# A change to a kernel

A Trainium2 kernel in raw Bass. Each change is traced through the code before it is run; then its result is given, and at the end why.

## The inputs

From the reference program:

~~~python
D_MODEL = 1024
BATCH = 1
SEQ = 2048
DEPTH = 1
D_MIX = D_MODEL
D_ATTN = D_MIX // 2
D_POOL = D_MIX - D_ATTN
HEAD_DIM = 64
N_Q_HEADS = D_ATTN // HEAD_DIM
N_KV_HEADS = 2
Q_PER_KV = N_Q_HEADS // N_KV_HEADS
D_KV = N_KV_HEADS * HEAD_DIM
WINDOW = 128
BLOCK = 128
N_BUCKETS = 32
MAX_DISTANCE = 128
POOL_WINDOWS = (2, 4, 8, 16)
N_POOL_GROUPS = len(POOL_WINDOWS)
POOL_GROUP = D_POOL // N_POOL_GROUPS
D_IN = 2 * D_ATTN + 2 * D_KV + 2 * D_POOL
EPS = 1e-6
NEG = -1e30
D_A = D_MODEL
D_B = D_MODEL
D_MIX_2 = D_A + D_B
N_GROUPS_A = 8
N_HEADS_B = 8
HEAD_DIM_B = D_B // N_HEADS_B
CHUNK = 128
SHORT_CONV = 3
FILTER_EMB = 33
FILTER_HIDDEN = 64
DECAY_TARGET = 1e-2
FAST_DECAY_PCT = 0.3
SLOW_DECAY_PCT = 1.5
D_IN_2 = 4 * D_A + 3 * D_B
_drawn_inputs = setup_inputs
def setup_inputs(seed=0):
    out = dict(first_inputs(seed))
    for name, value in second_inputs(seed + 1).items():
        if name != "x":
            out[name + "_2"] = value
    return out
def setup_inputs(seed=0):
    import zlib
    import numpy as np
    out = dict(_drawn_inputs(seed))
    spreads = {}
    factors = {'attn_sink': 8.0,
     'conv_b_2': 200.0,
     'filt_w1_2': 179.26,
     'filt_b1_2': 200.0,
     'filt_freq1_2': 200.0,
     'filt_w2_2': 168.854,
     'filt_b2_2': 200.0,
     'filt_freq2_2': 200.0,
     'filt_w3_2': 164.152,
     'filt_b3_2': 200.0,
     'filt_freq3_2': 200.0,
     'filt_w_out_2': 157.571,
     'sgu_norm_w_2': 11.095,
     'sgu_norm_b_2': 27.904,
     'sgu_b_2': 5.165,
     'conv_w_2': 2.972,
     'hyena_skip_2': 3.103}
    for name, (base, spread) in spreads.items():
        noise = np.random.default_rng([zlib.crc32(name.encode()), seed]).standard_normal(out[name].shape)
        drawn = base * np.exp(spread * noise) if base else spread * noise
        out[name] = __import__('jax').numpy.asarray(drawn.astype(out[name].dtype))
    for name, factor in factors.items():
        out[name] = (out[name] * factor).astype(out[name].dtype)
    return out
~~~

## The kernel

This version passes the check below. Parts that the changes do not touch are left out, as marked.

~~~python
import math
from contextlib import ExitStack
import concourse.bass as bass
import numpy as np
from concourse import mybir
F32 = mybir.dt.float32
F32R = mybir.dt.float32r
ALU = mybir.AluOpType
ACT = mybir.ActivationFunctionType
AX_X = mybir.AxisListType.X
P = 128
D = 1024
S = 2048
KD = D // P
# ... lines 15 to 45 left out
def filter_row(eng, dst, src, rows, r, loaded):
    k, n = (0, 0) if r == 0 else ((r + 2) // 3, (r + 2) % 3)
    for half in range(2):
        row = bass.AP(src.tensor, (n * rows + k) * S + 1024 * half, [[0, HID], [1, 1024]])
        eng.dma_start(dst[HID * half:HID * half + HID], row).then_inc(loaded, 16)
# ... lines 51 to 104 left out
def first_block(nc, ctx, A, M, WOH, WOL, FH, FL, PS, kept, x1_d, h1_d, h2_d, wv_d):
# ... lines 106 to 253 left out
    def first_sync(sp, ahead_of_last, behind_mix, behind_stores):
        xt = A["x"].rearrange("o (i p) d -> p (o i) d", p=P)
        def tokens(c):
            chunk = slice(X_CHUNKS[c], X_CHUNKS[c + 1])
# ... lines 258 to 275 left out
        for half in range(2):
            p = slice(HID * half, HID * half + HID)
            sp.dma_start(W1[p, 0], A["filt_w1_2"]).then_inc(const_in, 16)
            sp.dma_start(VEC[p], A["filt_vec"]).then_inc(const_in, 16)
        for j, (kind, g, e0) in enumerate(tiles1):
            if j == 0:
                continue
            if 5 <= j < 9:
                h = slice((j - 5) * REL_HEADS, (j - 4) * REL_HEADS)
# ... lines 285 to 340 left out
        for half in range(2):
            p = slice(HID * half, HID * half + HID)
# ... lines 343 to 366 left out
    def first_scalar(s, ahead_of_scale, ahead_of_square, behind_square):
# ... lines 368 to 429 left out
        def features_high(i):
            s.wait_ge(attn_done, 2 * i + 2)
            s.wait_ge(pt_in[i % 2], 16 * (i // 2 + 1))
            if i >= 2:
                s.wait_ge(mix_done, i - 1)
            s.activation(FH[:, i % 2, 0:4], GA[:, :, P * i:P * i + P], ACT.Copy).then_inc(fh_done, 1)
            s.activation(FH[:, i % 2, 4:8], FL[:, i % 2, 4:8].bitcast(F32), ACT.Copy).then_inc(fh_done, 1)
# ... lines 437 to 444 left out
        for st, (n, g) in enumerate(STEPS):
# ... lines 446 to 457 left out
            if st == len(STEPS) - 2:
                s.wait_ge(wo_in, 16 * KD)
                s.wait_ge(scores_done, len(STEPS))
                features_high(0)
                weights_high(0)
        weights_high(1)
        features_high(1)
        for k in range(2, KD):
            weights_high(k)
        for i in range(NT):
# ... lines 468 to 474 left out
            if i + 2 < NT:
                features_high(i + 2)
# ... lines 477 to 495 left out
    def first_vector(v, ahead_of_last):
# ... lines 497 to 613 left out
        def features_low(i):
            v.wait_ge(fh_done, 2 * i + 2)
            v.tensor_tensor(FL[:, i % 2, 0:4], GA[:, :, P * i:P * i + P], FH[:, i % 2, 0:4].bitcast(F32), ALU.subtract)
            v.tensor_tensor(FL[:, i % 2, 4:8], FL[:, i % 2, 4:8].bitcast(F32), FH[:, i % 2, 4:8].bitcast(F32),
                            ALU.subtract).then_inc(fl_done, 1)
        gate(len(STEPS) - 2)
        features_low(0)
# ... lines 621 to 623 left out
        features_low(1)
# ... lines 625 to 630 left out
        for i in range(NT):
# ... lines 632 to 645 left out
            if i + 2 < NT:
                features_low(i + 2)
# ... lines 648 to 834 left out
CH = 256
NCH = D // CH
CC_WORDS = 2 * CH + 32
class Kept:
    def __init__(self, ctx, nc):
# ... lines 840 to 846 left out
        self.ya_stored = [sem("ya_stored%d" % i) for i in range(2)]
        self.y_in = [sem("y_in%d" % i) for i in range(2)]
# ... lines 849 to 852 left out
        self.yh_done = sem("yh_done")
        self.yl_done = sem("yl_done")
EARLY_OPS = 39
def first_layer(v, link, x, vec, bufs, first, last):
# ... lines 857 to 875 left out
    def pair_sum(s_, e, n, part, t, tmp):
        stt(s_, n, -part, t, MUL, ADD)
# ... lines 878 to 880 left out
        stt(tmp, n, -part, tmp, MUL, SUB)
# ... lines 882 to 984 left out
def second_inputs(nc, A, PS, first, first_ctx, CC, HP, kept, h1_d, h2_d, vn_d, bi_d, u_d, gx_d, yb_d, wv_d):
    with ExitStack() as outer:
# ... lines 987 to 1011 left out
        WR = region(6144, 2, 1024)
# ... lines 1013 to 1033 left out
        def row_load(eng, r):
            if r >= 4:
                eng.wait_ge(row_used, r - 3)
            filter_row(eng, ROWS[r % 4], h1_d, HID, r, row_in[r % 4])
# ... lines 1038 to 1063 left out
        def weight_load(eng, w):
            e0 = tiles[weights[w]][2]
            eng.dma_start(WR[:, w % 2].rearrange("p (k e) -> p k e", e=P), wv2[:, :, e0:e0 + P]).then_inc(wr_in[w % 2], 16)
        with ExitStack() as ctx:
# ... lines 1068 to 1087 left out
            def values_sync(sp):
# ... lines 1089 to 1106 left out
                def filter_constants():
                    for half in range(2):
                        p = slice(HID * half, HID * half + HID)
# ... lines 1110 to 1172 left out
            def values_scalar(s_, ahead_of_last):
# ... lines 1174 to 1183 left out
                def features_high(i):
                    s_.wait_ge(hh_in[i % 4], 16 * (i // 4 + 1))
                    if i == 4:
                        s_.wait_ge(first.h1_done, 1)
                    elif i == 8:
                        s_.wait_ge(first.h1_stored, 32)
                        s_.wait_ge(first.hs_transposed, NT)
                    elif i == 12:
                        s_.wait_ge(first.ht_stored, 16 * NT)
                    s_.activation(HX[:, high_at(i)], raw(i), ACT.Copy).then_inc(high_done, 1)
                def ahead_of_scale():
                    values_high(0)
                    features_high(0)
                    features_high(1)
                def ahead_of_square():
                    values_high(1)
                def behind_square():
                    values_high(2)
                    features_high(2)
                    values_high(3)
                    features_high(3)
                first.scalar(s_, ahead_of_scale, ahead_of_square, behind_square)
                features_high(4)
                for s in range(STEPS):
                    if s + 5 < NT:
                        features_high(s + 5)
# ... lines 1210 to 1220 left out
            def values_vector(v, ahead_of_last):
# ... lines 1222 to 1231 left out
                def features_low(i):
                    v.wait_ge(high_done, i + 1)
                    v.tensor_tensor(HX[:, low_at(i)], raw(i), HX[:, high_at(i)].bitcast(F32), ALU.subtract).then_inc(low_done, 1)
                def first_split():
                    values_low(0)
                    features_low(0)
                    features_low(1)
                    values_low(1)
                    values_low(2)
                    features_low(2)
                    values_low(3)
                    features_low(3)
                first.vector(v, first_split)
                for s in range(STEPS):
# ... lines 1246 to 1270 left out
                    if s + 4 < NT:
                        features_low(s + 4)
# ... lines 1273 to 1348 left out
        with ExitStack() as ctx:
# ... lines 1350 to 1383 left out
            def low_ready(eng, w):
                if w < 2:
                    eng.wait_ge(wl_done, NV + w + 1)
                else:
                    eng.wait_ge(low_added, 16 * (w - 1))
# ... lines 1389 to 1392 left out
            def _(sp):
# ... lines 1394 to 1407 left out
                for j, (kind, n, _) in enumerate(tiles):
                    if kind == "u":
                        sp.wait_ge(sgu_done, n + 1)
                        sp.dma_start(yb_d[n], AB[n % 2]).then_inc(yb_stored[n % 2], 16)
# ... lines 1412 to 1449 left out
            def _(s):
# ... lines 1451 to 1460 left out
                for j, (kind, n, _) in enumerate(tiles):
# ... lines 1462 to 1483 left out
                    elif (kind, n) == LAST_TILE:
                        w = CW[:, 8 * CONV.index(kind) + n]
                        s.wait_ge(gx_stored, 16 * (n + 1))
                        for half in range(2):
                            s.wait_ge(last_half_done, half + 1)
                            part = slice(1024 * half, 1024 * half + 1024)
                            s.activation(AB[0][:, part], ps[:, part], ACT.Identity, bias=w[:, 3:4], scale=w[:, 1:2]).then_inc(last_evac, 1)
# ... lines 1491 to 1592 left out
            def _(t):
# ... lines 1594 to 1604 left out
                for j, (kind, n, _) in enumerate(tiles):
# ... lines 1606 to 1615 left out
                    elif kind == "third":
                        t.wait_ge(h2_done, 1)
                        for side in range(2):
                            for c in range(NTC):
                                p = slice(HID * (c // 2), HID * (c // 2) + HID)
# ... lines 1621 to 1646 left out
def reduce_angle(link, v, x, out, tmp):
    link(v.tensor_scalar(tmp, x, float(np.float32(0.5 / math.pi)), MAGIC, ALU.mult, ALU.add))
    link(v.tensor_scalar(tmp, tmp, MAGIC, None, ALU.subtract))
    for i, part in enumerate(TWO_PI):
        dst = out if i == len(TWO_PI) - 1 else x
        link(v.scalar_tensor_tensor(out=dst, in0=tmp, scalar=-part, in1=x, op0=ALU.mult, op1=ALU.add))
# ... lines 1653 to 1657 left out
def long_convolution(nc, A, CC, HP, KX, M, PS, kept, L, gx_d, u_d, ya_d, yb_d):
    with ExitStack() as ctx:
# ... lines 1660 to 1687 left out
        LAST = 2 * NCH - 1
        GX_LAST = region_of(HP, 0, 2, S // 2)
        YR, WR, GP = late_regions(KX)
# ... lines 1691 to 1706 left out
        def lag_of(cc):
            return 2 if cc == NCH - 1 else 1
# ... lines 1709 to 1746 left out
        gx_last_in = sem("gx_last_in")
        gx_used = sem("gx_used")
        skipped = sem("skipped")
        ya_done = sem("ya_done")
        ya_stored = kept.ya_stored
        block = ctx.enter_context(nc.Block())
        @block.sync
        def _(sp):
            def chunk_constants(cc):
                c0 = CH * cc
                if cc >= 2:
                    sp.wait_ge(k_weighted, 16 * (cc - 1))
                for d in range(2):
                    sp.dma_start(WOC[cc % 2][HID * d:HID * d + HID],
                                 A["filt_w_out_2"][:, D * d + c0:D * d + c0 + CH]).then_inc(chunk_in[cc % 2], 16)
            def channels_in(ug):
                if ug:
                    sp.wait_ge(utr_done, 4 * ug)
                sp.dma_start(UIN, u_d[ug]).then_inc(uin_in, 16)
            def gate_in(ug):
                if ug == LAST:
                    sp.wait_ge(utr_done, 4 * LAST + 4)
                elif ug:
                    sp.wait_ge(ya_stored[(ug - 1) % 2], 16 * ((ug + 1) // 2))
                sp.dma_start(gated(ug), u_d[ug]).then_inc(gu_last_in if ug == LAST else gu_in, 16)
            def gate_half(n):
                ug, half = n // 2, n % 2
                if ug == LAST:
                    sp.wait_ge(kgen_done, 16 * NCH)
                elif n >= 2:
                    sp.wait_ge(gx_used, n - 1)
                sp.dma_start(gate_part(n), gx_d[ug][:, 1024 * half:1024 * half + 1024]).then_inc(gx_last_in if ug == LAST else gx_in[half], 16)
            def gated_out(ug):
                sp.wait_ge(ya_done, ug + 1)
                sp.dma_start(ya_d[ug], gated(ug)).then_inc(ya_stored[ug % 2], 16)
            sp.wait_ge(kept.u_stored, 128)
            channels_in(0)
            for dst, name in ((AF, "c_fwd"), (AFU.rearrange("p a b -> p (a b)"), "c_fwd_u"), (AI, "c_inv"),
                              (SKIP, "hyena_skip_2"), (IDENT, "c_ident")):
                sp.dma_start(dst, A[name]).then_inc(const2_in, 16)
            sp.dma_start(M[:, 0:8192], A["c_fft"]).then_inc(fc_in, 16)
            chunk_constants(1)
            channels_in(1)
            sp.wait_ge(kept.gx_stored, 128)
            for cc in range(NCH):
                gate_in(2 * cc)
                gate_half(4 * cc)
                gate_half(4 * cc + 1)
                if cc + 1 < NCH:
                    if cc + 2 < NCH:
                        chunk_constants(cc + 2)
                    channels_in(2 * cc + 2)
                    channels_in(2 * cc + 3)
                    gate_half(4 * cc + 2)
                    gated_out(2 * cc)
                    gate_in(2 * cc + 1)
                    gate_half(4 * cc + 3)
                    gated_out(2 * cc + 1)
            gate_in(LAST)
            gate_half(2 * LAST)
            gate_half(2 * LAST + 1)
# ... lines 1808 to 1819 stand in the diff
            gated_out(LAST - 1)
            gated_out(LAST)
            for n in range(7, 9):
                sp.wait_ge(kept.wl_done, n - W_SLOTS + 1)
                late_weights(sp, A, WR, n, kept.wo_in)
            sp.wait_ge(ya_stored[0], 16 * NCH)
        @block.gpsimd
        def _(g):
            def absolute_added(kq):
                if kq < 16 or kq % 16 == 0:
                    return
                g.wait_ge(kabs_done, kq + 1)
                if sums_before(kq):
                    g.wait_ge(kabs_summed, 16 * sums_before(kq))
                g.dma_start(KSUM, KABS[kq % 2], accum_op=ALU.add).then_inc(kabs_summed, 16)
            for kq in range(16, 16 * NCH):
                g.wait_ge(k_weighted, kq - 3)
                g.dma_start(DEC[kq % 4], A["c_decay"][kq - 16]).then_inc(decay_in[kq % 4], 16)
                absolute_added(kq - 4)
            for kq in range(16 * NCH - 4, 16 * NCH):
                absolute_added(kq)
        @block.scalar
        def _(s):
            def decays(kq):
                if kq == 0:
                    s.wait_ge(kept.first_in, 64)
                if kq >= 4:
                    s.wait_ge(k_weighted, kq - 3)
                for x in range(2):
                    s.activation(DEC[kq % 4][:, CH * x:CH * x + CH], DELTA, ACT.Exp,
                                 scale=TNEG[:, 2 * kq + x:2 * kq + x + 1]).then_inc(decay_done, 1)
            def absolute(kq):
                cc, j = kq // 16, kq % 16
                s.wait_ge(k_weighted, kq + 1)
                out = KB[cc % 2][:, 512 * j:512 * j + 512]
                if j == 0:
                    if cc:
                        s.wait_ge(l1_done, cc)
                    s.activation(KSUM, out, ACT.Abs).then_inc(kabs_done, 1)
                else:
                    if cc == 0 and j > 2:
                        s.wait_ge(kabs_added, j - 2)
                    elif cc and j <= 2:
                        s.wait_ge(kabs_added, 15)
                        if cc > 1:
                            s.wait_ge(kabs_summed, 16 * 15 * (cc - 1))
                    elif cc:
                        s.wait_ge(kabs_summed, 16 * (sums_before(kq) - 1))
                    s.activation(KABS[j % 2], out, ACT.Abs).then_inc(kabs_done, 1)
            def inputs_out(ug):
                for q in range(4):
                    n = 4 * ug + q
                    s.wait_ge(utr_done, n + 1)
                    if q == 0 and ug:
                        s.wait_ge(au_done, 8 * ug)
                    s.activation(UIP[:, 2 * q:2 * q + 2], PS[:, q % 2, :].rearrange("p (a y c) -> p a y c", a=2, y=2),
                                 ACT.Copy).then_inc(ui_done, 1)
            def skip(ug):
                if ug == LAST:
                    s.wait_ge(gu_last_in, 16)
                else:
                    s.wait_ge(gu_in, 16 * (ug + 1))
                s.activation(gated(ug), gated(ug), ACT.Copy, scale=SKIP[:, ug:ug + 1]).then_inc(skipped, 1)
            def inverse_out(n):
                s.wait_ge(inv_done, n + 1)
                s.activation(UTB[:, n % 16], PS[:, 6, :].rearrange("p (y c) -> p y c", y=2), ACT.Copy).then_inc(z_done, 1)
            decays(0)
            for kq in range(16):
                if kq < 15:
                    decays(kq + 1)
                absolute(kq)
            s.wait_ge(const2_in, 16 * 5)
            inputs_out(0)
            inputs_out(1)
            for cc in range(NCH):
                for p in range(16):
                    n = 16 * cc + p
                    bank, ks = banks_of(n)[0], KS[:, p % 3]
                    s.wait_ge(kf_done, n + 1)
                    if n >= 3:
                        s.wait_ge(pm_done, n - 2)
                    for to in range(2):
                        s.activation(ks[HID * to:HID * to + HID, 0], PS[0:HID, bank, :], ACT.Copy).then_inc(ks_done, 1)
                    for to in range(2):
                        s.activation(ks[HID * to:HID * to + HID, 1], PS[HID:P, bank, :], ACT.Copy,
                                     scale=1.0 - 2.0 * to).then_inc(ks_done, 1)
                    if p == 0:
                        s.wait_ge(ks_done, ks_count(n) - 1)
                        s.activation(ks[0:1, 1, 0:CH], PS[HID:HID + 1, bank, 0:CH], ACT.Copy, scale=-1.0).then_inc(ks_done, 1)
                    if p >= lag_of(cc):
                        inverse_out(n - lag_of(cc))
                    if p:
                        if cc + 1 < NCH:
# ... lines 1913 to 1919 stand in the diff
                    weights_high(s, kept, L, 0)
                    weights_high(s, kept, L, 1)
                    inverse_out(16 * cc + 15)
                    s.wait_ge(pm_done, 64)
                    weights_high(s, kept, L, 2)
                    skip(2 * cc)
                    weights_high(s, kept, L, 3)
                    skip(2 * cc + 1)
                    for n in range(4, W_EARLY):
                        weights_high(s, kept, L, n)
                    continue
                absolute(16 * cc + 31)
                for n in range(16 * cc + 16 - lag_of(cc), 16 * cc + 16):
                    inverse_out(n)
                skip(2 * cc)
                inputs_out(2 * cc + 2)
                inputs_out(2 * cc + 3)
                skip(2 * cc + 1)
        @block.vector
        def _(v):
            v.memset(ONES, 1.0).then_inc(ones_set, 1)
            def weighted(kq):
                cc, j = kq // 16, kq % 16
                v.wait_ge(kgen_done, kq + 1)
                if cc:
                    v.wait_ge(decay_in[kq % 4], 16 * ((kq - 16) // 4 + 1))
                else:
                    v.wait_ge(decay_done, 2 * kq + 2)
                if j == 0 and cc >= 2:
                    v.wait_ge(ia_done, 8 * (cc - 1))
                out = KB[cc % 2][:, 512 * j:512 * j + 512]
                v.tensor_tensor(out.rearrange("p (c x) -> p x c", x=2), PS[:, sample_bank(kq), :].rearrange("p (x c) -> p x c", x=2),
                                DEC[kq % 4].rearrange("p (x c) -> p x c", x=2), ALU.mult).then_inc(k_weighted, 1)
            def summed(kq):
                j = kq
                if j:
                    v.wait_ge(kabs_done, kq + 1)
                    if j > 1:
                        v.wait_ge(kabs_added, j - 1)
                    v.tensor_tensor(KSUM, KSUM, KABS[j % 2], ALU.add).then_inc(kabs_added, 1)
            def filter_turned(cc, groups):
                for g in groups:
                    n = 16 * cc + g
                    if g == 0:
                        v.wait_ge(kabs_done, 16 * cc + 16)
                    v.wait_ge(ak_done, n + 1)
                    v.transpose(KTC[cc % 2][:, 16 * g:16 * g + 16], PS[:, n % 4, :]).then_inc(kt_done, 1)
            def inputs_turned(ug):
                ct = ug % 2
                for g in range(4):
                    n = 4 * ug + g
                    v.wait_ge(au_done, 2 * n + 2)
                    if g == 0 and ct == 0 and ug:
                        v.wait_ge(it_done, 2 * ug)
                    v.transpose(UTC[:, P * ct + 32 * g:P * ct + 32 * g + 32],
                                PS[:, 2 * (g % 2):2 * (g % 2) + 2, :].rearrange("p x (c i) -> p c x i", i=16)).then_inc(ut_done, 1)
            def outputs_turned(ug, halves=(0, 1)):
                cc, ct = ug // 2, ug % 2
                v.wait_ge(z_done, 16 * cc + 16)
                for h in halves:
                    c = P * ct + 64 * h
                    v.transpose(KTC[cc % 2][:, c:c + 64], UTC[:, c:c + 64]).then_inc(it_done, 1)
            def norm(cc):
                v.wait_ge(l1_done, cc + 1)
                for ct in range(2):
                    v.tensor_scalar(RL[:, cc % 2, ct:ct + 1], PS[:, 6 + ct, 0:1], 1e-6, None, ALU.add).then_inc(l1_read, 1)
                v.wait_ge(l1_read, 2 * cc + 2)
                v.reciprocal(RL[:, cc % 2], RL[:, cc % 2]).then_inc(rl_done, 1)
            def gate(ug):
                cc = ug // 2
                v.wait_ge(rl_done, cc + 1)
                v.wait_ge(skipped, ug + 1)
                gu = gated(ug).rearrange("p (m i) -> p i m", i=32)
                for q in range(4):
                    v.wait_ge(ia_done, 4 * ug + q + 1)
                    v.scalar_tensor_tensor(out=gu[:, 8 * q:8 * q + 8], in0=PS[:, 4 + q, :].rearrange("p (i m) -> p i m", m=64),
                                           scalar=RL[:, cc % 2, ug % 2:ug % 2 + 1], in1=gu[:, 8 * q:8 * q + 8],
                                           op0=ALU.mult, op1=ALU.add).then_inc(yc_done, 1)
            def gate_product(ug):
                v.wait_ge(yc_done, 4 * ug + 4)
                for half in range(2):
                    if ug == LAST:
                        v.wait_ge(gx_last_in, 32)
                    else:
                        v.wait_ge(gx_in[half], 16 * (ug + 1))
                    part = gated(ug)[:, 1024 * half:1024 * half + 1024]
                    ins = v.tensor_tensor(part, part, gate_part(2 * ug + half), ALU.mult).then_inc(gx_used, 1)
                v.wait_ge(gx_used, 2 * ug + 2)
                v.sem_inc(ya_done, 1)
            for kq in range(16):
                weighted(kq)
                if kq > 1:
                    summed(kq - 2)
            filter_turned(0, range(0, 1))
            summed(14)
            filter_turned(0, range(1, 2))
            summed(15)
            filter_turned(0, range(2, 16))
            norm(0)
            inputs_turned(0)
            inputs_turned(1)
            for cc in range(NCH):
                for p in range(16):
                    n = 16 * cc + p
                    u, ks = PS[:, banks_of(n)[1], :], KS[:, p % 3]
                    v.wait_ge(uf_done, n + 1)
                    v.wait_ge(ks_done, ks_count(n))
                    if n:
                        v.wait_ge(y_done, n)
                    v.tensor_tensor(PM[:, 0], u, ks[:, 0], ALU.mult)
                    v.tensor_tensor(PM[0:HID, 1], u[HID:P], ks[0:HID, 1], ALU.mult)
                    v.tensor_tensor(PM[HID:P, 1], u[0:HID], ks[HID:P, 1], ALU.mult).then_inc(pm_done, 1)
                    v.wait_ge(pm_done, n + 1)
                    v.tensor_tensor(UTB[:, p], PM[:, 0].rearrange("p (y c) -> p y c", y=2),
                                    PM[:, 1].rearrange("p (y c) -> p y c", y=2), ALU.subtract).then_inc(y_done, 1)
# ... lines 2035 to 2041 stand in the diff
                    outputs_turned(2 * cc)
                    weights_low(v, kept, L, 2)
                    outputs_turned(2 * cc + 1)
                    weights_low(v, kept, L, 3)
                    gate(2 * cc)
                    gate_product(2 * cc)
                    gate(2 * cc + 1)
                    gate_product(2 * cc + 1)
                    for n in range(4, W_EARLY):
                        weights_low(v, kept, L, n)
                    continue
                if cc + 1 < NCH:
                    filter_turned(cc + 1, range(0, 6))
                    outputs_turned(2 * cc, (0,))
                    filter_turned(cc + 1, range(6, 11))
                    outputs_turned(2 * cc, (1,))
                    filter_turned(cc + 1, range(11, 16))
                    norm(cc + 1)
                outputs_turned(2 * cc + 1)
                gate(2 * cc)
                if cc + 1 < NCH:
                    inputs_turned(2 * cc + 2)
                gate_product(2 * cc)
                if cc + 1 < NCH:
                    inputs_turned(2 * cc + 3)
                gate(2 * cc + 1)
                gate_product(2 * cc + 1)
        @block.tensor
        def _(t):
            h3 = H3.rearrange("p (m i) -> p i m", i=32)
            u16 = UIN.rearrange("p (k i) -> p i k", i=16)
            def generate(kq):
                cc, j = kq // 16, kq % 16
                if j == 0:
                    if cc:
                        t.wait_ge(chunk_in[cc % 2], 32 * ((cc + 1) // 2))
                    else:
                        t.wait_ge(kept.first_in, 64)
                if kq >= 16:
                    t.wait_ge(k_weighted, kq)
                elif kq >= 2:
                    t.wait_ge(k_weighted, kq - 1)
                if j == 0 and cc >= 2:
                    t.wait_ge(yc_done, 8 * (cc - 1))
                if j == 0 and cc:
                    t.wait_ge(l1_read, 2 * cc)
                for x in range(2):
                    for d in range(2):
                        p = slice(HID * d, HID * d + HID)
                        ins = t.matmul(PS[p, sample_bank(kq), CH * x:CH * x + CH], h3[p, 2 * j + x], WOC[cc % 2][p],
                                       start=True, stop=True)
                ins.then_inc(kgen_done, 1)
            def filter_first(cc):
                t.wait_ge(k_weighted, 16 * cc + 16)
                if cc:
                    t.wait_ge(pm_done, 16 * cc)
                for g in range(16):
                    n = 16 * cc + g
                    if g >= 4:
                        t.wait_ge(kt_done, n - 3)
# ... lines 2102 to 2152 left out
            def second_stage(cc):
# ... lines 2154 to 2166 left out
                for p in range(16):
# ... lines 2168 to 2172 left out
                    if cc + 1 < NCH:
                        generate(n + 16)
                for n in range(16 * cc + 16 - lag_of(cc), 16 * cc + 16):
                    inverse(n)
            def inverse_first(ug):
                cc, ct = ug // 2, ug % 2
                t.wait_ge(it_done, 2 * ug + 2)
                t.wait_ge(z_done, 16 * cc + 16)
                t.wait_ge(l1_read, 2 * cc + (4 if cc + 1 < NCH else 2))
                it = KTB[cc % 2]
                for q in range(4):
                    if ct:
                        t.wait_ge(yc_done, 4 * ug - 3 + q)
                    for x in range(8):
                        i = 8 * q + x
                        ins = t.matmul(PS[:, 4 + q, HID * x:HID * x + HID], it[:, i // 2, i % 2, P * ct:P * ct + P], AI,
                                       start=True, stop=True)
                    ins.then_inc(ia_done, 1)
            for kq in range(16):
                generate(kq)
            t.wait_ge(const2_in, 16 * 5)
            filter_first(0)
            inputs_turn(0)
            inputs_first(0)
            inputs_turn(1)
            inputs_first(1)
            t.wait_ge(fc_in, 16)
            for cc in range(NCH):
                second_stage(cc)
                if cc + 1 == NCH:
                    t.wait_ge(pm_done, 64)
                    first_products(t, kept, L, PS, 0)
                    first_products(t, kept, L, PS, 1)
                    inverse_first(2 * cc)
                    first_products(t, kept, L, PS, 2)
                    inverse_first(2 * cc + 1)
                    for n in range(3, W_EARLY - 1):
                        first_products(t, kept, L, PS, n)
                    continue
                if cc + 1 < NCH:
                    filter_first(cc + 1)
                    inputs_turn(2 * cc + 2)
                inverse_first(2 * cc)
                if cc + 1 < NCH:
                    inputs_first(2 * cc + 2)
                    inputs_turn(2 * cc + 3)
                inverse_first(2 * cc + 1)
                if cc + 1 < NCH:
                    inputs_first(2 * cc + 3)
KY = 2 * KD
W_SLOTS = 3
W_ORDER = list(range(KD, KY)) + list(range(KD))
W_EARLY = 6
ROWS_BEHIND = 3
W_AT = ([2048 * n for n in range(10)] + [25600 + 2048 * n for n in range(4)] + [38912, None])
YH_AT, YL_AT = (34816, 36864), (21504, 23552)
class Late:
    def __init__(self, nc, KX):
        at = [(w, w + 1024) if w is not None else (33792, 20480) for w in W_AT]
        self.WH = [placed(nc, "WH_%d" % n, h, [D], F32R) if h else on_top(nc, "WH_%d" % n, [D], F32R) for n, (h, _) in enumerate(at)]
        self.WL = [placed(nc, "WL_%d" % n, l, [D], F32R) for n, (_, l) in enumerate(at)]
        self.YH = [placed(nc, "YH_%d" % i, YH_AT[i], [KY, P], F32R) for i in range(2)]
        self.YL = [placed(nc, "YL_%d" % i, YL_AT[i], [KY, P], F32R) for i in range(2)]
# ... lines 2236 to 2250 stand in the diff
    s.activation(L.WH[n][:, :], L.WR[:, n % W_SLOTS], ACT.Copy).then_inc(kept.wh_done, 1)
# ... lines 2252 to 2257 stand in the diff
    wh, wl = (w[n][:, TC * half:TC * half + TC] for w in (L.WH, L.WL))
    dst = PS[:, 2 * (i % 4) + half, :]
    t.matmul(dst, yh, wh, start=(n == 0), stop=False)
    t.matmul(dst, yl, wh, start=False, stop=False)
    return t.matmul(dst, yh, wl, start=False, stop=(n == KY - 1))
# ... lines 2263 to 2274 stand in the diff
    return region_of(KX, 0, 2, KY, P), region_of(KX, 2 * KY * P, W_SLOTS, D), region_of(KX, 2 * KY * P + W_SLOTS * D, D)
def output(nc, A, HP, PS, kept, L, x1_d, ya_d, yb_d, out, o_stored):
    with ExitStack() as ctx:
        def sem(name):
            return ctx.enter_context(nc.semaphore(name))
        def sbuf(name, shape, dtype):
            return ctx.enter_context(nc.sbuf_tensor(name, [P] + shape, dtype))
        YR, WR, GP = L.YR, L.WR, L.GP
        X1, JUNK = WR[:, 0:2], WR[:, 2]
        O = region_of(HP, 0, 2, D)
        SSQ, NEGH = placed(nc, "SSQ", 41984, [NT], F32), placed(nc, "NEGH", 41984 + NT, [1], F32)
        wo_in, y_in = kept.wo_in, kept.y_in
        wl_done, yh_done, yl_done = kept.wl_done, kept.yh_done, kept.yl_done
        x1_in = [sem("x1_in%d" % i) for i in range(2)]
        mm_done = sem("mm4_done")
        ssq_done = sem("ssq4_done")
        pool_step = sem("pool4_step")
        rstd_done = sem("rstd4_done")
        scaled = sem("scaled4")
        o_done = sem("o_done")
        block = ctx.enter_context(nc.Block())
# ... lines 2296 to 2307 stand in the diff
            for i in (2, 3):
                features(i)
            sp.wait_ge(wl_done, KY)
            for i in range(NT + 1):
                b = i % 2
                if i < NT:
                    if i >= 2:
                        sp.wait_ge(o_done, i - 1)
# ... lines 2316 to 2322 stand in the diff
            for b in range(2):
                sp.wait_ge(o_stored[b], 16 * NT // 2)
        @block.gpsimd
        def _(g):
            g.memset(NEGH[:], -0.5).then_inc(pool_step, 1)
            for i in range(NT):
                g.wait_ge(ssq_done, i + 1)
                g.tensor_scalar(SSQ[:, i:i + 1], SSQ[:, i:i + 1], 1.0 / D, EPS, ALU.mult, ALU.add).then_inc(pool_step, 1)
                g.wait_ge(pool_step, i + 2)
                g.tensor_tensor(SSQ[:, i:i + 1], SSQ[:, i:i + 1], NEGH[:], ALU.pow).then_inc(rstd_done, 1)
# ... lines 2333 to 2345 stand in the diff
                s.wait_ge(mm_done, i + 1)
                if i + 2 < NT:
                    tile_high(i + 2)
                if i:
                    s.wait_ge(ssq_done, i)
                ps = PS[:, 2 * (i % 4):2 * (i % 4) + 2, :].rearrange("p a b -> p (a b)")
                s.activation(JUNK, ps, ACT.Square, accum_out=SSQ[:, i:i + 1]).then_inc(ssq_done, 1)
# ... lines 2353 to 2364 stand in the diff
                b = i % 2
                ps = PS[:, 2 * (i % 4):2 * (i % 4) + 2, :].rearrange("p a b -> p (a b)")
                if i + 2 < NT:
                    tile_low(i + 2)
                v.wait_ge(rstd_done, i + 1)
                if i >= 2:
                    v.wait_ge(o_stored[b], 16 * (i // 2))
                v.scalar_tensor_tensor(out=O[:, b], in0=ps, scalar=SSQ[:, i:i + 1], in1=GP, op0=ALU.mult,
                                       op1=ALU.mult).then_inc(scaled, 1)
                v.wait_ge(scaled, i + 1)
                v.wait_ge(x1_in[b], 16 * (i // 2 + 1))
                v.tensor_tensor(O[:, b], O[:, b], X1[:, b], ALU.add).then_inc(o_done, 1)
        @block.tensor
# ... lines 2378 to 2384 stand in the diff
                    ins.then_inc(mm_done, 1)
            for n in range(W_EARLY - 1, KY + ROWS_BEHIND):
                if n < KY:
                    row(0, n)
# ... lines 2389 to 2395 stand in the diff
                    for n in range(KY):
                        ins = product(t, L, PS, i, n, half)
                ins.then_inc(mm_done, 1)
def build(nc, A, out):
    with ExitStack() as ctx:
        PS = ctx.enter_context(nc.psum_tensor("PS", [P, 8, 512], F32))
        x1_d = scratch(nc, "x1_scratch", (S, D))
        vn_d = scratch(nc, "vn_scratch", (S, D))
        h1_d = scratch(nc, "h1_scratch", (3, HID, S))
        gx_d = scratch(nc, "gx_scratch", (8, P, S))
        yb_d = scratch(nc, "yb_scratch", (8, P, S))
        u_d = scratch(nc, "u_scratch", (8, P, S))
        ya_d = scratch(nc, "ya_scratch", (8, P, S))
        o_stored = [ctx.enter_context(nc.semaphore("o_stored%d" % i)) for i in range(2)]
        h2_d = scratch(nc, "h2_scratch", (NT, P, KD * P))
        bi_d = scratch(nc, "bi_scratch", (8, P, P))
        kept = Kept(ctx, nc)
        WOH, WOL = placed(nc, "WOH", WOH_AT, [KD, D], F32R), placed(nc, "WOL", WOL_AT, [KD, D], F32R)
        wv_d = scratch(nc, "wv_scratch", (D, TC))
        M = on_top(nc, "M1", [M_WORDS], F32)
        FH, FL = (placed(nc, name, M_WORDS + 2 * KD * P * i, [2, KD, P], F32R) for i, name in enumerate(("FH", "FL")))
        first_ctx = ExitStack()
        first = first_block(nc, first_ctx, A, M, WOH, WOL, FH, FL, PS, kept, x1_d, h1_d, h2_d, wv_d)
        with nc.sbuf_tensor("CC", [P, CC_WORDS], F32) as CC, nc.sbuf_tensor("HP", [P, S], F32) as HP:
            second_inputs(nc, A, PS, first, first_ctx, CC, HP, kept, h1_d, h2_d, vn_d, bi_d, u_d, gx_d, yb_d, wv_d)
            KX = placed(nc, "KX", 42252, [32 * CH], F32)
            L = Late(nc, KX)
            with nc.sbuf_tensor("M3", [P, 42252], F32) as M:
                long_convolution(nc, A, CC, HP, KX, M, PS, kept, L, gx_d, u_d, ya_d, yb_d)
            output(nc, A, HP, PS, kept, L, x1_d, ya_d, yb_d, out, o_stored)
def t5_buckets():
    rel = np.arange(-255, 256)
    n = np.abs(rel)
    nf = np.maximum(n, 1).astype(np.float32)
    big = 8 + (np.log(nf / np.float32(8)) / np.float32(math.log(16.0)) * np.float32(8)).astype(np.int32)
    b = np.where(rel > 0, 16, 0) + np.where(n < 8, n, np.minimum(big, 15))
    onehot = (np.arange(32)[:, None] == b[None, :]) & (n <= P)[None, :]
    mask = np.where(n <= P, 0.0, -1e30)
    return onehot.astype(np.float32), np.broadcast_to(mask, (H, REL)).astype(np.float32).copy()
def fft_constants():
    N = 2 * S
    b = np.arange(32)
    n1 = np.arange(64)[:, None]
    c64 = np.zeros((64, 2, 32))
    c64[:, 0] = np.cos(2 * np.pi * n1 * b / 64)
    c64[:, 1] = -np.sin(2 * np.pi * n1 * b / 64)
    c64[:, 1, 0] = (-1.0) ** n1[:, 0]
    fwd = np.zeros((2, 32, 2, 2, 2, 32))
    for s in range(2):
        fwd[:, :, s, s] = c64.reshape(2, 32, 2, 32)
    inv64 = np.linalg.inv(c64.reshape(64, 64))
    inva = np.zeros((2, 2, 32, 32, 2))
    for s in range(2):
        inva[s, :, :, :, s] = inv64[:, :32].reshape(2, 32, 32)
    k2 = np.arange(64)
    n2 = np.arange(32)[None, :] + 32 * np.arange(2)[:, None]
    strips, inverse = [], []
    for bb in range(32):
        re = np.zeros((2, 2, 32, 64))
        im = np.zeros((2, 2, 32, 64))
# ... lines 2456 to 2491 left out
def constants():
# ... lines 2493 to 2513 left out
    later = c["c_delta"].reshape(NCH, 1, 1, 1, CH)[1:]
# ... lines 2515 to 2517 left out
def heads_paired(a, first, axis):
    a = np.array(a)
    at = np.concatenate([np.arange(HD) + first + HD * h for h in HEAD_ORDER])
    to = [slice(None)] * a.ndim
    to[axis] = slice(first, first + H * HD)
# ... lines 2523 to 2556 left out
~~~

## The check

Each version is built for the chip and then run in the instruction-level simulator with its race detector on. The run must end, and the outputs must be finite and agree with the reference within bounds. A version can fail by a data race, a semaphore race, a deadlock, NaN or inf, wrong values, a read of memory that it has not written, or a refusal by the build. The simulator fills memory that was never written with NaN and refuses most reads of bytes that still belong to an earlier tile. The race detector takes semaphore waits and drains, with what follows from them, as order. Queue order serves between TensorE's matmuls and transposes, except in the row-tile case below; on another engine it does not order a compute instruction's write after an earlier compute instruction's read, whatever the distance. It also counts as data races, when nothing orders them, two engines on one PSUM bank and 32-partition quadrant, reads included; two matmuls from different row tiles of one tiling mode into one bank and quadrant; and two Pool instructions in which different Q7 cores both read or both write the same 16 partitions, the cores being counted from each operand's start partition. A wait on an engine's compute instruction covers its earlier compute instructions. Most reads of SBUF or PSUM bytes last written under another tensor's name are refused, padding included.

## Change 1, to the kernel above

~~~diff
--- before.py
+++ after.py
@@ -1808,12 +1808,16 @@
             sp.wait_ge(ia_done, 4 * (LAST - 1))
             for b in range(2):
                 sp.wait_ge(kept.yb_stored[b], 64)
-            late_features(sp, YR, yb_d, 1, 0, kept.y_in)
+            late_features(sp, YR, yb_d, 0, 0, kept.y_in)
             late_weights(sp, A, WR, 0, kept.wo_in)
-            late_features(sp, YR, yb_d, 1, 1, kept.y_in)
+            late_features(sp, YR, yb_d, 0, 1, kept.y_in)
             for n in range(1, W_SLOTS):
                 late_weights(sp, A, WR, n, kept.wo_in)
             sp.dma_start(GP, A["post_norm_w_2"].partition_broadcast(P)).then_inc(kept.gp_in, 16)
+            for b in range(2):
+                sp.wait_ge(ya_stored[b], 16 * (NCH - 1))
+            for i in range(2):
+                late_features(sp, YR, ya_d, 1, i, kept.y_in)
             for n in range(W_SLOTS, 7):
                 sp.wait_ge(kept.wl_done, n - W_SLOTS + 1)
                 late_weights(sp, A, WR, n, kept.wo_in)
@@ -1913,7 +1917,7 @@
                             absolute(n + 15)
                         elif p in (12, 13):
                             s.wait_ge(au_done, 64)
-                            features_high(s, kept, L, p - 12, 1)
+                            features_high(s, kept, L, p - 12, 0)
                 if cc + 1 == NCH:
                     s.wait_ge(uf_done, 64)
                     inverse_out(16 * cc + 14)
@@ -2035,7 +2039,7 @@
                     if cc + 1 < NCH:
                         weighted(n + 16)
                     elif p in (13, 14):
-                        features_low(v, kept, L, p - 13, 1)
+                        features_low(v, kept, L, p - 13, 0)
                 if cc + 1 == NCH:
                     weights_low(v, kept, L, 0)
                     weights_low(v, kept, L, 1)
@@ -2236,15 +2240,17 @@
         self.YR, self.WR, self.GP = late_regions(KX)
 def place_of(i, k):
     return (k + KD * (i % 2)) % KY
-def part_of(i, half):
-    return slice(place_of(i, KD * half), place_of(i, KD * half) + KD)
-def features_high(s, kept, L, i, half):
-    s.wait_ge(kept.y_in[i], 32 - 16 * half)
-    part = part_of(i, half)
+GROUPS_OF = (slice(KD, KY), slice(0, KD - 2), slice(KD - 2, KD))
+def part_of(i, part):
+    groups = GROUPS_OF[part]
+    return slice(place_of(i, groups.start), place_of(i, groups.start) + groups.stop - groups.start)
+def features_high(s, kept, L, i, n):
+    s.wait_ge(kept.y_in[i], 16 * (n + 1))
+    part = part_of(i, n)
     s.activation(L.YH[i][:, part], L.YR[:, i, part], ACT.Copy).then_inc(kept.yh_done, 1)
-def features_low(v, kept, L, i, half):
-    v.wait_ge(kept.yh_done, 2 - 2 * half + i + 1)
-    part = part_of(i, half)
+def features_low(v, kept, L, i, n):
+    v.wait_ge(kept.yh_done, 2 * n + i + 1)
+    part = part_of(i, n)
     v.tensor_tensor(L.YL[i][:, part], L.YR[:, i, part], L.YH[i][:, part].bitcast(F32), ALU.subtract).then_inc(kept.yl_done, 1)
 def weights_high(s, kept, L, n):
     s.wait_ge(kept.wo_in[n % W_SLOTS], 16 * (n // W_SLOTS + 1))
@@ -2252,6 +2258,8 @@
 def weights_low(v, kept, L, n):
     v.wait_ge(kept.wh_done, n + 1)
     v.tensor_tensor(L.WL[n][:, :], L.WR[:, n % W_SLOTS], L.WH[n][:, :].bitcast(F32), ALU.subtract).then_inc(kept.wl_done, 1)
+def part_with(n):
+    return 0 if n < KD else 1 if n < KY - 2 else 2
 def product(t, L, PS, i, n, half):
     at = place_of(i, W_ORDER[n])
     yh, yl = L.YH[i % 2][:, at], L.YL[i % 2][:, at]
@@ -2263,12 +2271,13 @@
 def first_products(t, kept, L, PS, n):
     t.wait_ge(kept.wl_done, n + 1)
     for i in range(2):
-        t.wait_ge(kept.yl_done, 2 * (n // KD) + i + 1)
+        t.wait_ge(kept.yl_done, 2 * part_with(n) + i + 1)
         for half in range(2):
             ins = product(t, L, PS, i, n, half)
     return ins
-def late_features(eng, YR, yd, half, i, landed):
-    eng.dma_start(YR[:, i % 2, part_of(i, half)], yd.rearrange("k p t -> p k t")[:, :, P * i:P * i + P]).then_inc(landed[i % 2], 16)
+def late_features(eng, YR, yd, n, i, landed):
+    groups = slice(0, KD) if n == 0 else GROUPS_OF[n]
+    eng.dma_start(YR[:, i % 2, part_of(i, n)], yd.rearrange("k p t -> p k t")[:, groups, P * i:P * i + P]).then_inc(landed[i % 2], 16)
 def late_weights(eng, A, WR, n, landed):
     eng.dma_start(WR[:, n % W_SLOTS], A["w_out_2"].rearrange("(k p) e -> k p e", p=P)[W_ORDER[n]]).then_inc(landed[n % W_SLOTS], 16)
 def late_regions(KX):
@@ -2296,12 +2305,13 @@
         @block.sync
         def _(sp):
             def features(i):
-                late_features(sp, YR, ya_d, 0, i, y_in)
-                late_features(sp, YR, yb_d, 1, i, y_in)
+                for groups, yd in ((slice(0, KD), ya_d), (slice(KD, KY), yb_d)):
+                    part = slice(place_of(i, groups.start), place_of(i, groups.start) + KD)
+                    sp.dma_start(YR[:, i % 2, part], yd.rearrange("k p t -> p k t")[:, :, P * i:P * i + P]).then_inc(y_in[i % 2], 16)
             for b in range(2):
                 sp.wait_ge(kept.ya_stored[b], 16 * NCH)
             for i in range(2):
-                late_features(sp, YR, ya_d, 0, i, y_in)
+                late_features(sp, YR, ya_d, 2, i, y_in)
             for n in range(9, KY):
                 sp.wait_ge(wl_done, n - W_SLOTS + 1)
                 late_weights(sp, A, WR, n, wo_in)
@@ -2316,7 +2326,7 @@
                     sp.dma_start(X1[:, b], x1_d[P * i:P * i + P]).then_inc(x1_in[b], 16)
                 if i:
                     if 4 <= i + 2 < NT:
-                        sp.wait_ge(yl_done, i + 3)
+                        sp.wait_ge(yl_done, i + 5)
                         features(i + 2)
                     sp.wait_ge(o_done, i)
                     sp.dma_start(out[0, P * (i - 1):P * i], O[:, (i - 1) % 2]).then_inc(o_stored[(i - 1) % 2], 16)
@@ -2333,13 +2343,13 @@
         @block.scalar
         def _(s):
             def tile_high(i):
-                s.wait_ge(y_in[i % 2], 32 * (i // 2 + 1))
+                s.wait_ge(y_in[i % 2], 32 * (i // 2 + 1) + 16)
                 s.wait_ge(mm_done, i - 1)
                 s.activation(L.YH[i % 2][:, :], YR[:, i % 2], ACT.Copy).then_inc(yh_done, 1)
             for n in range(W_EARLY, KY):
-                if n == KD:
+                if part_with(n) != part_with(n - 1):
                     for i in range(2):
-                        features_high(s, kept, L, i, 0)
+                        features_high(s, kept, L, i, part_with(n))
                 weights_high(s, kept, L, n)
             s.wait_ge(wl_done, KY)
             for i in range(NT):
@@ -2353,12 +2363,12 @@
         @block.vector
         def _(v):
             def tile_low(i):
-                v.wait_ge(yh_done, i + 3)
+                v.wait_ge(yh_done, i + 5)
                 v.tensor_tensor(L.YL[i % 2][:, :], YR[:, i % 2], L.YH[i % 2][:, :].bitcast(F32), ALU.subtract).then_inc(yl_done, 1)
             for n in range(W_EARLY, KY):
-                if n == KD:
+                if part_with(n) != part_with(n - 1):
                     for i in range(2):
-                        features_low(v, kept, L, i, 0)
+                        features_low(v, kept, L, i, part_with(n))
                 weights_low(v, kept, L, n)
             v.wait_ge(kept.gp_in, 16)
             for i in range(NT):
@@ -2378,7 +2388,7 @@
         def _(t):
             def row(i, n):
                 t.wait_ge(wl_done, n + 1)
-                t.wait_ge(yl_done, 2 * (n // KD) + i + 1)
+                t.wait_ge(yl_done, 2 * part_with(n) + i + 1)
                 for half in range(2):
                     ins = product(t, L, PS, i, n, half)
                 if n == KY - 1:
@@ -2389,7 +2399,7 @@
                 if n - ROWS_BEHIND >= W_EARLY - 1:
                     row(1, n - ROWS_BEHIND)
             for i in range(2, NT):
-                t.wait_ge(yl_done, i + 3)
+                t.wait_ge(yl_done, i + 5)
                 if i >= 4:
                     t.wait_ge(scaled, i - 3)
                 for half in range(2):
~~~

### Trace

1. The hunks in order.
 - Convolution SP: the early load becomes part 0 (`yb_d`). New waits `ya_stored[b] >= 48` are followed by two part 1 loads from `ya_d` into `YR`, on `y_in[0]` and `y_in[1]`.
 - Convolution scalar and vector: argument 1 becomes 0.
 - Helpers: `GROUPS_OF` makes three parts, and `part_of`, `features_high` and `features_low` get new counts.
 - `part_with` is new; `first_products` and `late_features` are changed.
 - Output SP: `features(i)` is written out, part 2 is loaded at the start, and `yl_done` goes to i + 5.
 - Output scalar and vector: `tile_high` waits 16 more and `tile_low` waits i + 5. The parts are split at n = 8 and n = 14.
 - Output tensor: `yl_done` waits are changed.

2. Slices.
 - Part 0, i = 0: `place_of(0, 8)` = 8, slice 8:16. For i = 1: (8 + 8) % 16 = 0, slice 0:8.
 - Part 1: i = 0 gives 0:6 and i = 1 gives 8:14.
 - Part 2: i = 0 gives 6:8 and i = 1 gives 14:16.
 - The three parts tile 16 places for each i. The DRAM sides are yb groups 0:8, ya 0:6 and ya 6:8. The shapes match, with no overlap.

3. Is `ya_d[0:6]` written before part 1 reads it? `gated_out` runs for ug 0 to 5 inside the cc loop. `ya_stored[0]` counts ug 0, 2, 4 and `ya_stored[1]` counts 1, 3, 5, each reaching 48. `gated_out(LAST - 1)` is later on SP, so no increment of ug 6 or 7 can stand in for these. The DRAM read is ordered by the full count.

4. Is the destination free? `YR` is `KX` words 0:4096. Part 1 adds places 0:6 of i = 0 and 8:14 of i = 1. The wait `sp.wait_ge(ia_done, 4 * (LAST - 1))`, value 24, stands before all the late loads. It means that the inverse reads of ug 0 to 5 have ended. That same wait lets WR and the other halves of YR be filled. The assignment of KB and KTB to `KX` is in lines left out; the printed lines show no later user of these words.

5. Deadlock from the new waits? `ya_stored` 48 needs `gate_product(5)`, which is before cc = 3 on vector and needs `skipped` 6 from scalar, also before cc = 3. SP issued `gated_out(5)` already. Nothing there needs later SP work, so the waits end.

6. Semaphore counts. `y_in[i]` climbs 16 (part 0), 32 (part 1), 48 (part 2), then 32 for each later tile. `tile_high(2)` waits 32·2 + 16 = 80 = 48 + 32, so the totals agree. `yh_done` and `yl_done` reach 6 for tiles 0 and 1. Tile i makes i + 5: tile 2 gives 7, and `t.wait_ge(yl_done, 7)` agrees. The SP wait ahead of `features(i + 2)`, `yl_done >= i + 5`, covers tile i (i = 2: 7). `features_high(.., n)` for i = 1, n = 2 makes 6, which agrees with 2·2 + 1 + 1.

7. Can different increments meet one of these waits? Scalar at cc = 3, p = 12 runs `features_high(s, kept, L, 0, 0)`, which waits `y_in[0] >= 16`. SP issues the part 0 load with +16 on `y_in[0]`, then weights, GP, the two `ya_stored` waits, then the part 1 load with another +16 on `y_in[0]`. Between the two loads SP waits on nothing that shows part 0 landed or scalar passed its wait. By step 5 `ya_stored` 48 depends only on work before cc = 3. Both loads can therefore be in flight together. The Trainium skill's page on DMA bandwidth and descriptors says that two DMAs in flight on one semaphore let a wait pass early, because engine completions of the later one fill the count, and that completion is not FIFO per issuing engine. So 16 can be reached with some of part 0 still missing. The same holds for `y_in[1]` at p = 13.

8. Did the old code have this? Its second load on `y_in[i]` stood in `output`'s block, after scalar had passed the 16 wait in the convolution block. So the new second load is what removes the order.

9. The same question at 32. In the output block SP issues part 2 with +16 after `ya_stored` 64. Nobody has waited `y_in >= 32` by then; scalar does so at n = 8 of the output. Whether part 2 increments can meet that wait too is left open here.

10. When is YR overwritten? SP loads weights for n = 9 to 15. The last wait is `wl_done >= 15 - 3 + 1 = 13`. Then `features(2)` overwrites all of `YR[:, 0]` and `features(3)` all of `YR[:, 1]`. Vector now runs `features_low(.., 2)` at n = 14, after `weights_low(13)`, which takes `wl_done` to 14. `wl_done` 13 covers only up to `weights_low(12)`. So the reads of `YR[:, 0, 6:8]` and `YR[:, 1, 14:16]` by scalar and vector are not ordered before the overwrite. Before the change the last reads were at n = 8, under `wl_done` 9, and 13 covered them. This is a data race, in the later block.

11. PE: `row(i, n)` for n = 8 to 13 waits for part 1 (`yl_done` 3 or 4), and for n = 14, 15 part 2 (5 or 6). Groups are W_ORDER[8..13] = 0..5 and W_ORDER[14..15] = 6, 7, so the parts match. In `first_products`, n reaches at most 4, so part 0 applies. No fault here.

12. Weighing. Two faults stand: the waits on `y_in` that mixed DMA increments can meet, in the convolution block, and the overwrite of YR in the output block. Neither depends on left-out lines. The semaphore one is met earlier, and the printed lines give it no order on any schedule. The forecast is a semaphore race, with a data race as the alternative if the detector lets same-queue DMA increments count as ordered.

Verdict before the run: it fails with a semaphore race (chance of passing: 4 in 100).

### Result

The version failed with a semaphore race.

~~~text
SemaphoreRace: Activation (I-17699) waits for semaphore $113 y_in0 >= 16, which can be met by SP (I-16625) (incremented it to 16) and also by SP (I-16633) (incremented it to 32): on hardware the wait may pass after either.
~~~

## Trying a fix

Step 7 found it: Activation I-17699 waits `y_in0 >= 16`, SP I-16625 is the part 0 load and I-16633 the part 1 load. Step 10 holds too. The part 1 loads need the earlier count; `features(2)` and `features(3)` need `yl_done` 5 and 6.

~~~diff
--- before.py
+++ after.py
@@ -1818,4 +1818,5 @@
                 sp.wait_ge(ya_stored[b], 16 * (NCH - 1))
             for i in range(2):
+                sp.wait_ge(kept.y_in[i], 16)
                 late_features(sp, YR, ya_d, 1, i, kept.y_in)
             for n in range(W_SLOTS, 7):
@@ -2312,4 +2313,5 @@
                 sp.wait_ge(kept.ya_stored[b], 16 * NCH)
             for i in range(2):
+                sp.wait_ge(y_in[i], 32)
                 late_features(sp, YR, ya_d, 2, i, y_in)
             for n in range(9, KY):
@@ -2317,4 +2319,5 @@
                 late_weights(sp, A, WR, n, wo_in)
             for i in (2, 3):
+                sp.wait_ge(yl_done, i + 3)
                 features(i)
             sp.wait_ge(wl_done, KY)
~~~

Parts 1 and 2 are now issued only after `y_in[i]` holds 16 and 32, so their increments follow the counted ones. `yl_done` 5 and 6 come after all scalar and vector reads of the two YR halves and after the waits for 48. Their producers need no later SP work, since part 2 and all weights are already issued, so no deadlock is expected. What remains is the use of `KX` in left-out lines. Chance of passing: 88 in 100.

The patched version passed the check.

The run confirms that the patched version passes; it was not run on a chip. The patch cures the faults of steps 7 and 10 and keeps the three parts. It gives up having two parts of one tile in flight, and SP issues nothing else while it waits for a part to land. The waits for `yl_done` 5 and 6 follow from the code, but no run tested them alone or the waits for 32 alone, so neither is proven necessary by a run.

## Why change 1 failed

The Trainium skill's DMA page gives the rule: two DMAs in flight that share a semaphore can satisfy a wait before the first has landed. In the kernel before the change, the second load stood in `output`, a later block than scalar's wait for 16. For step 10 the rule is that a buffer which compute instructions read may be refilled by a DMA only after a wait or an explicit drain that covers its last readers. A chip would be harmed: scalar could copy rows of `YR` that had not landed.

The trace in hindsight. The forecast was right. Step 7 decided it, with step 5 showing that the `ya_stored` waits do not separate the loads.

The first result settles only the doubt on `y_in[0]` at 16. It does not show step 10's overwrite, and no run had it as its only fault.

Step 10 holds. The patch's waits for `yl_done` 5 and 6 order the increments of `features(2)` and `features(3)` after the waits for 48.

Step 4 left the use of `KX` by KB and KTB to omitted lines and said so. The patched version keeps those loads under the same `ia_done` wait, and its run reported no fault there.

To carry over. When a change splits a DMA load into more parts on one semaphore, look at each wait for a count short of the total: every increment that it does not count must be ordered after the increments that it counts, or after the wait itself. Parts that are only waited for together, as the two loads of `features(i)` are, may be in flight together. Check also that the wait guarding reuse of the buffer still covers the last part's readers.
